# A change to a kernel

A Trainium2 kernel in Tile for eight cores. Each change is traced through the code before it is run; then its result is given, and at the end why.

## The inputs

From the reference program:

~~~python
D_MODEL = 2048
BATCH = 1
SEQ = 512
DEPTH = 1
CHUNK = 64
HEAD_DIM = 128
N_HEADS_SB = 8
N_HEADS_FOX = 8
W_SB = N_HEADS_SB * HEAD_DIM
W_FOX = N_HEADS_FOX * HEAD_DIM
MIX_WIDTH = W_SB + W_FOX
IN_COLS = 3 * W_SB + 3 * W_FOX + N_HEADS_FOX
D_FF = 4 * D_MODEL
Q_BLOCK = 128
EPS = 1e-6
kernel_name = "hybrid_stickbreaking_fox_block"
_drawn_inputs = setup_float32
def setup_float32(seed: int = 0) -> dict:
    key = jax.random.key(0)
    ks = jax.random.split(key, 12)
    f32 = jnp.float32
    x = jax.random.normal(ks[0], (BATCH, SEQ, D_MODEL), f32)
    g_attn = 1.0 + 0.05 * jax.random.normal(ks[1], (DEPTH, D_MODEL), f32)
    w_in = jax.random.normal(ks[2], (DEPTH, D_MODEL, IN_COLS), f32) * D_MODEL ** -0.5
    b_f = jax.random.uniform(ks[3], (DEPTH, N_HEADS_FOX), f32, 1.0, 4.0)
    g_out_sb = 1.0 + 0.05 * jax.random.normal(ks[4], (DEPTH, W_SB), f32)
    g_out_fox = 1.0 + 0.05 * jax.random.normal(ks[5], (DEPTH, W_FOX), f32)
    w_out = jax.random.normal(ks[6], (DEPTH, MIX_WIDTH, D_MODEL), f32) * MIX_WIDTH ** -0.5
    g_mlp = 1.0 + 0.05 * jax.random.normal(ks[7], (DEPTH, D_MODEL), f32)
    w_up = jax.random.normal(ks[8], (DEPTH, D_MODEL, D_FF), f32) * D_MODEL ** -0.5
    w_down = jax.random.normal(ks[9], (DEPTH, D_FF, D_MODEL), f32) * D_FF ** -0.5
    g_final = 1.0 + 0.05 * jax.random.normal(ks[10], (D_MODEL,), f32)
    return {"x": x, "g_attn": g_attn, "w_in": w_in, "b_f": b_f,
            "g_out_sb": g_out_sb, "g_out_fox": g_out_fox, "w_out": w_out,
            "g_mlp": g_mlp, "w_up": w_up, "w_down": w_down, "g_final": g_final}
def setup_float32(seed=0):
    import zlib
    import numpy as np
    out = dict(_drawn_inputs(seed))
    spreads = {}
    factors = {}
    for name, (base, spread) in spreads.items():
        noise = np.random.default_rng([zlib.crc32(name.encode()), seed]).standard_normal(out[name].shape)
        drawn = base * np.exp(spread * noise) if base else spread * noise
        out[name] = __import__('jax').numpy.asarray(drawn.astype(out[name].dtype))
    for name, factor in factors.items():
        out[name] = (out[name] * factor).astype(out[name].dtype)
    return out
def setup_inputs():
    return {k: jnp.asarray(v).astype(jnp.bfloat16) for k, v in setup_float32(0).items()}
~~~

## The kernel

This version passes the check below.

~~~python
import numpy as np
from concourse import mybir, bass
BF = mybir.dt.bfloat16
F32 = mybir.dt.float32
ACT = mybir.ActivationFunctionType
OP = mybir.AluOpType
AX = mybir.AxisListType
EPS = 1e-6
SCALE = 128 ** -0.5
BIG = -1.0e30
def input_shard_spec():
    a = ("core_a", "core_b", "hbm")
    return {"w_up": (None, None, a), "w_down": (None, a, None)}
def kernel(tc, ins, outs):
    nc = tc.nc
    x, w_in, w_out = ins["x"], ins["w_in"], ins["w_out"]
    w_up, w_down = ins["w_up"], ins["w_down"]
    out = outs[0]
    G8 = [list(range(8))]
    sp_pid = nc.sync.partition_id()
    tab = np.zeros((128, 32), np.float32)
    for p in range(128):
        tab[p, p % 16] = 1.0
        tab[p, 16 + p // 8] = 1.0
    tab_d = nc.inline_tensor(tab)
    from contextlib import ExitStack
    es = ExitStack()
    with es:
        cp = es.enter_context(tc.sbuf_pool(name="cp", bufs=1))
        wp = es.enter_context(tc.sbuf_pool(name="wp", bufs=1))
        rp = es.enter_context(tc.sbuf_pool(name="rp", bufs=1))
        sp = es.enter_context(tc.sbuf_pool(name="sp", bufs=2))
        pp = es.enter_context(tc.psum_pool(name="pp", bufs=1))
        def ps(shape, dt=F32):
            return pp.tile(shape, dt, tag="mm", name="mm", bufs=3)
        def pz(shape, dt=F32):
            return pp.tile(shape, dt, tag="pz", name="pz", bufs=3)
        def pt_(shape, dt=F32):
            return pp.tile(shape, dt, tag="pt", name="pt", bufs=2)
        nc.scalar.preload_act_table_set("natural_log_exp_and_others")
        es.enter_context(tc.manual_schedule(engines={mybir.EngineType.PE}))
        early = tc.sbuf_pool(name="early", bufs=1)
        ep = early.__enter__()
        xt = []
        for i in range(4):
            xt.append(ep.tile([128, 2048], BF, name=f"x{i}"))
        def load_x(i):
            nc.sync.dma_start(out=xt[i][:], in_=x[0, i * 128:(i + 1) * 128, :])
        def load_w(dst, col, n=128):
            nc.sync.dma_start(
                out=dst,
                in_=w_in[0, :, bass.ds(sp_pid * n + col, n)].rearrange("(k p) c -> p k c", p=128))
        wq_s = ep.tile([128, 16, 128], BF, name="wq_s")
        wk_s = ep.tile([128, 16, 128], BF, name="wk_s")
        wq_f = ep.tile([128, 16, 128], BF, name="wq_f")
        wk_f = ep.tile([128, 16, 128], BF, name="wk_f")
        wv = ep.tile([128, 16, 257], BF, name="wv")
        load_x(0)
        grow = cp.tile([34, 128], BF, name="grow")
        nc.sync.dma_start(out=grow[0:16, :], in_=ins["g_attn"][0].rearrange("(k p) -> k p", p=128))
        load_x(1)
        load_w(wq_s[:], 0)
        load_x(2)
        load_x(3)
        load_w(wk_s[:], 1024)
        load_w(wv[:, :, 0:128], 2048)
        load_w(wv[:, :, 128:256], 5120)
        load_w(wv[:, :, 256:257], 6144, 1)
        load_w(wq_f[:], 3072)
        load_w(wk_f[:], 4096)
        nc.sync.dma_start(out=grow[16:32, :], in_=ins["g_mlp"][0].rearrange("(k p) -> k p", p=128))
        nc.sync.dma_start(out=grow[32:33, :], in_=ins["g_out_sb"][0:1, bass.ds(sp_pid * 128, 128)])
        nc.sync.dma_start(out=grow[33:34, :], in_=ins["g_out_fox"][0:1, bass.ds(sp_pid * 128, 128)])
        bfr = cp.tile([128, 1], BF, name="bfr")
        nc.sync.dma_start(out=bfr[:], in_=ins["b_f"][0, bass.ds(sp_pid, 1)].partition_broadcast(128))
        tabs = cp.tile([128, 32], F32, name="tabs")
        nc.sync.dma_start(out=tabs[:], in_=tab_d[:])
        wo = wp.tile([128, 2, 2048], BF, name="wo")
        nc.sync.dma_start(out=wo[:, 0, :], in_=w_out[0, bass.ds(sp_pid * 128, 128), :])
        nc.sync.dma_start(out=wo[:, 1, :], in_=w_out[0, bass.ds(sp_pid * 128 + 1024, 128), :])
        xres = []
        for b in range(4):
            t = cp.tile([128, 256], BF, name=f"xres{b}")
            nc.sync.dma_start(out=t[:], in_=x[0, bass.ds(sp_pid * 16 + b * 128, 16), :]
                              .rearrange("t (c d) -> (t c) d", c=8))
            xres.append(t)
        gfin = cp.tile([128, 256], BF, name="gfin")
        nc.sync.dma_start(out=gfin[:], in_=ins["g_final"][:].rearrange("(c d) -> c d", c=8)
                          .unsqueeze(0).to_broadcast([16, 8, 256]))
        wu = []
        for c in range(4):
            t = wp.tile([128, 16, 256], BF, name=f"wu{c}")
            nc.sync.dma_start(out=t[:], in_=w_up[0, :, c * 256:(c + 1) * 256].rearrange("(k p) c -> p k c", p=128))
            wu.append(t)
        g = nc.gpsimd
        ones = cp.tile([128, 512], BF, name="ones")
        g.memset(ones[:], 1.0)
        ident = cp.tile([128, 128], BF, name="ident")
        g.affine_select(out=ident[:], in_=ones[:, 0:128], pattern=[[-1, 128]], compare_op=OP.is_equal,
                        fill=0.0, base=0, channel_multiplier=1)
        epsb = cp.tile([128, 1], F32, name="epsb")
        g.memset(epsb[:], EPS)
        zer = cp.tile([128, 512], BF, name="zer")
        g.memset(zer[:], 0.0)
        nones = cp.tile([128, 512], BF, name="nones")
        g.memset(nones[:], -1.0)
        negm = cp.tile([128, 2, 256], BF, name="negm")
        g.affine_select(out=negm[:], in_=zer[:].rearrange("p (a b) -> p a b", a=2), pattern=[[-128, 2], [1, 256]],
                        compare_op=OP.is_gt, fill=BIG, base=0, channel_multiplier=-1)
        ntri = cp.tile([128, 128], BF, name="ntri")
        g.affine_select(out=ntri[:], in_=nones[:, 0:128], pattern=[[-1, 128]], compare_op=OP.is_ge,
                        fill=0.0, base=0, channel_multiplier=1)
        ntx = cp.tile([128, 512], BF, name="ntx")
        g.affine_select(out=ntx[:], in_=nones[:], pattern=[[1, 512]], compare_op=OP.is_ge,
                        fill=0.0, base=0, channel_multiplier=-1)
        mq = cp.tile([128, 128], BF, name="mq")
        g.affine_select(out=mq[:], in_=zer[:, 0:128], pattern=[[-1, 128]], compare_op=OP.is_ge,
                        fill=BIG, base=0, channel_multiplier=1)
        sel = cp.tile([128, 8, 16, 8], BF, name="sel")
        g.memset(sel[:], 0.0)
        for c in range(8):
            g.tensor_copy(sel[:, c, :, c], tabs[:, 0:16])
        gsum = cp.tile([128, 16, 8], F32, name="gsum")
        g.tensor_copy(gsum[:], tabs[:, 16:32].unsqueeze(2).to_broadcast([128, 16, 8]))
        bf32 = cp.tile([128, 1], F32, name="bf32")
        g.tensor_copy(bf32[:], bfr[:])
        gT = cp.tile([128, 16], F32, name="gT")
        gp = pt_([128, 64], BF)
        nc.tensor.transpose(gp[:, 0:16], grow[0:16, :], ident[0:16, 0:16])
        nc.vector.tensor_copy(gT[:], gp[:, 0:16])
        hT = [ep.tile([128, 16, 256], BF, name=f"hT{h}") for h in range(2)]
        def rstd_of(ss, n):
            lnv = sp.tile([128, 1], F32, tag="lnv", name="lnv", bufs=4)
            nc.scalar.activation(lnv[:], ss, ACT.Ln, bias=epsb[:], scale=1.0 / n)
            r = sp.tile([128, 1], F32, tag="rstd", name="rstd", bufs=4)
            nc.scalar.activation(r[:], lnv[:], ACT.Exp, scale=-0.5)
            return r
        def norm_block(i):
            junk = sp.tile([128, 2048], BF, tag="junk", name="junk", bufs=1)
            ss = sp.tile([128, 1], F32, tag="ss", name="ss", bufs=4)
            if i % 2 == 0:
                nc.scalar.activation(junk[:], xt[i][:], ACT.Square, accum_out=ss[:])
            else:
                nc.vector.scalar_tensor_tensor(out=junk[:], in0=xt[i][:], scalar=1.0, in1=xt[i][:],
                                               op0=OP.mult, op1=OP.mult, accum_out=ss[:])
            r = rstd_of(ss[:], 2048.0)
            nc.vector.tensor_scalar(out=xt[i][:], in0=xt[i][:], scalar1=r[:], scalar2=None, op0=OP.mult)
            h, b = i // 2, i % 2
            for kq in range(2):
                tp = ps([128, 8, 128], BF)
                for k in range(8):
                    kk = kq * 8 + k
                    nc.tensor.transpose(tp[:, k, :], xt[i][:, kk * 128:(kk + 1) * 128], ident[:])
                nc.vector.tensor_tensor(
                    out=hT[h][:, kq * 8:(kq + 1) * 8, b * 128:(b + 1) * 128], in0=tp[:],
                    in1=gT[:, kq * 8:(kq + 1) * 8].unsqueeze(2).to_broadcast([128, 8, 128]), op=OP.mult)
        gT2 = cp.tile([128, 18], F32, name="gT2")
        def gains2():
            gp2 = pt_([128, 64], BF)
            nc.tensor.transpose(gp2[:, 0:34], grow[:, :], ident[0:34, 0:34])
            nc.vector.tensor_copy(gT2[:], gp2[:, 16:34])
        qs = cp.tile([128, 512], BF, name="qs")
        ks = cp.tile([128, 512], BF, name="ks")
        qf = cp.tile([128, 512], BF, name="qf")
        kf = cp.tile([128, 512], BF, name="kf")
        vs = [cp.tile([128, 128], BF, name=f"vs{i}") for i in range(4)]
        vf = [cp.tile([128, 128], BF, name=f"vf{i}") for i in range(4)]
        fl = [cp.tile([128, 2], F32, name=f"fl{h}") for h in range(2)]
        def qkv_t(dst, w, h, scale, eng):
            p = ps([128, 256])
            for k in range(16):
                nc.tensor.matmul(p[:], lhsT=w[:, k, :], rhs=hT[h][:, k, :], start=(k == 0), stop=(k == 15))
            d = dst[:, h * 256:(h + 1) * 256]
            if eng == "a":
                nc.scalar.activation(d, p[:], ACT.Copy, scale=scale)
            else:
                nc.vector.tensor_scalar(out=d, in0=p[:], scalar1=scale, scalar2=None, op0=OP.mult)
        def qkv_v(i):
            h, b = i // 2, i % 2
            p = ps([128, 257])
            for k in range(16):
                nc.tensor.matmul(p[:], lhsT=hT[h][:, k, b * 128:(b + 1) * 128], rhs=wv[:, k, :],
                                 start=(k == 0), stop=(k == 15))
            nc.vector.tensor_copy(vs[i][:], p[:, 0:128])
            nc.scalar.activation(vf[i][:], p[:, 128:256], ACT.Copy)
            nc.vector.tensor_scalar(out=fl[h][:, b:b + 1], in0=p[:, 256:257], scalar1=bf32[:], scalar2=None, op0=OP.add)
        lfb = {}
        def gates(h):
            ab = sp.tile([128, 2], F32, tag="g_ab", name="g_ab")
            nc.scalar.activation(ab[:], fl[h][:], ACT.Abs)
            e = sp.tile([128, 2], F32, tag="g_e", name="g_e")
            nc.scalar.activation(e[:], ab[:], ACT.Exp, scale=-1.0)
            l = sp.tile([128, 2], F32, tag="g_l", name="g_l")
            nc.scalar.activation(l[:], e[:], ACT.Ln, bias=1.0)
            lf = sp.tile([128, 2], F32, tag="g_lf", name="g_lf")
            nc.vector.scalar_tensor_tensor(out=lf[:], in0=fl[h][:], scalar=0.0, in1=l[:], op0=OP.min, op1=OP.subtract)
            hib = sp.tile([128, 2], BF, tag="g_hi", name="g_hi")
            nc.vector.tensor_copy(hib[:], lf[:])
            lo = sp.tile([128, 2], F32, tag="g_lo", name="g_lo")
            nc.vector.tensor_tensor(out=lo[:], in0=lf[:], in1=hib[:], op=OP.subtract)
            for b in range(2):
                i = 2 * h + b
                th = cp.tile([128, 128], BF, name=f"lfh{i}")
                tl = cp.tile([128, 128], BF, name=f"lfl{i}")
                nc.vector.tensor_scalar(out=th[:], in0=ones[:, 0:128], scalar1=lf[:, b:b + 1], scalar2=None, op0=OP.mult)
                nc.vector.tensor_scalar(out=tl[:], in0=ones[:, 0:128], scalar1=lo[:, b:b + 1], scalar2=None, op0=OP.mult)
                lfb[i] = (th, tl)
        mixT = [cp.tile([128, 2, 128], BF, name=f"mixT{i}") for i in range(4)]
        def head_out(i, head, o, rs):
            junk = sp.tile([128, 128], BF, tag="hj", name="hj")
            ss = sp.tile([128, 1], F32, tag="hss", name="hss", bufs=4)
            if rs is None:
                nc.scalar.activation(junk[:], o[:], ACT.Square, accum_out=ss[:])
            else:
                nc.scalar.activation(junk[:], o[:], ACT.Square, scale=rs[:], accum_out=ss[:])
            r = rstd_of(ss[:], 128.0)
            on = sp.tile([128, 128], BF, tag="on", name="on", bufs=4)
            if rs is None:
                nc.vector.tensor_scalar(out=on[:], in0=o[:], scalar1=r[:], scalar2=None, op0=OP.mult)
            else:
                nc.vector.tensor_scalar(out=on[:], in0=o[:], scalar1=r[:], scalar2=rs[:], op0=OP.mult, op1=OP.mult)
            yield
            tp = pt_([128, 128], BF)
            nc.tensor.transpose(tp[:], on[:], ident[:])
            nc.vector.tensor_scalar(out=mixT[i][:, head, :], in0=tp[:], scalar1=gT2[:, 16 + head:17 + head],
                                    scalar2=None, op0=OP.mult)
        def sb(h):
            n2 = h + 1
            q = qs[:, h * 256:(h + 1) * 256]
            zp, hi, lo = [], [], []
            for jp in range(n2):
                z = pz([128, 2, 256])
                nc.tensor.matmul(z[:], lhsT=ident[:],
                                 rhs=(negm[:] if jp == h else zer[:].rearrange("p (a b) -> p a b", a=2)),
                                 start=True, stop=True)
                for jj in range(2):
                    j = 2 * jp + jj
                    nc.tensor.matmul(z[:, jj, :], lhsT=ks[:, j * 128:(j + 1) * 128], rhs=q, start=False, stop=True,
                                     skip_group_check=True)
                zp.append(z)
            for jp in reversed(range(n2)):
                z = zp[jp]
                ab = sp.tile([128, 2, 256], F32, tag="ab", name="ab")
                nc.scalar.activation(ab[:], z[:], ACT.Abs)
                nc.scalar.activation(ab[:], ab[:], ACT.Exp, scale=-1.0)
                nc.scalar.activation(ab[:], ab[:], ACT.Ln, bias=1.0)
                s = sp.tile([128, 2, 256], F32, tag="spl", name="spl")
                nc.vector.scalar_tensor_tensor(out=s[:], in0=z[:], scalar=0.0, in1=ab[:], op0=OP.max, op1=OP.add)
                th = sp.tile([128, 2, 256], BF, tag="sphi", name="sphi", bufs=3)
                nc.vector.tensor_copy(th[:], s[:])
                tl = sp.tile([128, 2, 256], BF, tag="splo", name="splo", bufs=3)
                nc.vector.tensor_tensor(out=tl[:], in0=s[:], in1=th[:], op=OP.subtract)
                hi.insert(0, th)
                lo.insert(0, tl)
            yield
            aT = [None] * n2
            for jp in reversed(range(n2)):
                z = zp[jp]
                for jj in range(2):
                    j = 2 * jp + jj
                    seq = [(jq, t) for jq in range(j, 2 * n2) for t in (hi, lo)]
                    for n, (jq, t) in enumerate(seq):
                        nc.tensor.matmul(z[:, jj, :], lhsT=(ntri[:] if jq == j else nones[:, 0:128]),
                                         rhs=t[jq // 2][:, jq % 2, :], start=False, stop=True,
                                         skip_group_check=True)
                a = sp.tile([128, 2, 256], BF, tag="aT", name="aT", bufs=3)
                nc.scalar.activation(a[:], z[:], ACT.Exp)
                aT[jp] = a
            yield
            gens = []
            for b in range(2):
                i = 2 * h + b
                o = pt_([128, 128])
                for j in range(i + 1):
                    nc.tensor.matmul(o[:], lhsT=aT[j // 2][:, j % 2, b * 128:(b + 1) * 128], rhs=vs[j][:],
                                     start=(j == 0), stop=(j == i))
                gn = head_out(i, 0, o, None)
                next(gn)
                gens.append(gn)
            yield
            for gn in gens:
                fin_gen(gn)
        def fox(i):
            nk = (i + 1) * 128
            z = pz([128, 512])
            nc.tensor.matmul(z[:, 0:nk], lhsT=qf[:, i * 128:(i + 1) * 128], rhs=kf[:, 0:nk], start=True, stop=True)
            for j in range(i + 1):
                for t in range(2):
                    nc.tensor.matmul(z[:, j * 128:nk], lhsT=lfb[j][t][:], rhs=ntx[:, 0:nk - j * 128],
                                     start=False, stop=True, skip_group_check=True)
            nc.tensor.matmul(z[:, i * 128:nk], lhsT=ident[:], rhs=mq[:], start=False, stop=True, skip_group_check=True)
            nm = sp.tile([128, 1], F32, tag="nm", name="nm")
            nc.vector.tensor_reduce(out=nm[:], in_=z[:, 0:nk], axis=AX.X, op=OP.max, negate=True)
            p = sp.tile([128, 512], BF, tag="pf", name="pf")
            s = sp.tile([128, 1], F32, tag="psm", name="psm")
            nc.scalar.activation(p[:, 0:nk], z[:, 0:nk], ACT.Exp, bias=nm[:], accum_out=s[:])
            rs = sp.tile([128, 1], F32, tag="prs", name="prs")
            nc.vector.reciprocal(rs[:], s[:])
            yield
            tp = pt_([128, 4, 128], BF)
            for j in range(i + 1):
                nc.tensor.transpose(tp[:, j, :], p[:, j * 128:(j + 1) * 128], ident[:])
            pT = sp.tile([128, 4, 128], BF, tag="pT", name="pT")
            nc.vector.tensor_copy(pT[:, 0:i + 1, :], tp[:, 0:i + 1, :])
            yield
            o = pt_([128, 128])
            for j in range(i + 1):
                nc.tensor.matmul(o[:], lhsT=pT[:, j, :], rhs=vf[j][:], start=(j == 0), stop=(j == i))
            gn = head_out(i, 1, o, rs)
            next(gn)
            yield
            fin_gen(gn)
        def fin_gen(gn):
            for _ in gn:
                pass
        rcv = [rp.tile([128, 2048], BF, name=f"rcv{b}") for b in range(4)]
        hh = [rp.tile([128, 2, 8, 16, 16], BF, name=f"hh{h}") for h in range(2)]
        x1 = [cp.tile([128, 256], F32, name=f"x1_{b}") for b in range(4)]
        r2 = [cp.tile([128, 1], F32, name=f"r2_{b}") for b in range(4)]
        def a2a(cc, sem, dst, src):
            inc = cc.remote_dma_broadcast_einops(dst[:], src[:], remote_sem=sem, rearrange="R (S t) f -> S (R t) f")
            cc.wait_inc(sem, inc, acquire=[dst[:]])
        def evac4(pt, banks):
            for c in range(4):
                if c % 2 == 0:
                    nc.scalar.activation(pt[:, c * 512:(c + 1) * 512], banks[c][:], ACT.Copy)
                else:
                    nc.vector.tensor_copy(pt[:, c * 512:(c + 1) * 512], banks[c][:])
        def outproj(cc, i):
            banks = []
            for c in range(4):
                p = ps([128, 512])
                for hd in range(2):
                    nc.tensor.matmul(p[:], lhsT=mixT[i][:, hd, :], rhs=wo[:, hd, c * 512:(c + 1) * 512],
                                     start=(hd == 0), stop=(hd == 1))
                banks.append(p)
            pt = sp.tile([128, 2048], BF, tag="part", name="part", bufs=2)
            evac4(pt, banks)
            a2a(cc, cc.sems[i], rcv[i], pt)
        def sum8(rc):
            y = pz([128, 256])
            for c in range(8):
                nc.tensor.matmul(y[:], lhsT=sel[:, c, :, :], rhs=rc[:, c * 256:(c + 1) * 256], start=(c == 0), stop=(c == 7))
            return y
        def gsq(src):
            junk = sp.tile([128, 256], BF, tag="j2", name="j2")
            ss = sp.tile([128, 1], F32, tag="ss2", name="ss2")
            nc.scalar.activation(junk[:], src, ACT.Square, accum_out=ss[:])
            gs = pt_([128, 1])
            nc.tensor.matmul(gs[:], lhsT=gsum[:].rearrange("p a b -> p (a b)"), rhs=ss[:], start=True, stop=True)
            return gs
        def mid(cc, i):
            h, b = i // 2, i % 2
            y = sum8(rcv[i])
            nc.vector.tensor_tensor(out=x1[i][:], in0=y[:], in1=xres[i][:], op=OP.add)
            xb = sp.tile([128, 256], BF, tag="xb", name="xb")
            nc.scalar.activation(xb[:], x1[i][:], ACT.Copy)
            tp = pt_([128, 2, 128], BF)
            for hf in range(2):
                nc.tensor.transpose(tp[:, hf, :], xb[:, hf * 128:(hf + 1) * 128], ident[:])
            xs = sp.tile([128, 16, 16], BF, tag="xs", name="xs")
            nc.vector.tensor_tensor(
                out=xs[:].rearrange("p (c a) t -> p a t c", a=2),
                in0=tp[:].rearrange("p a (t c) -> p a t c", c=8),
                in1=gT2[:, 0:16].rearrange("p (c a) -> p a c", a=2).unsqueeze(2).to_broadcast([128, 2, 16, 8]),
                op=OP.mult)
            inc = cc.remote_dma_broadcast_einops(hh[h][:, b].rearrange("p r k t -> p r (k t)"),
                                                 xs[:].rearrange("p k t -> p (k t)"),
                                                 remote_sem=cc.sems[4 + i], repeat="R p f -> S p R f")
            cc.wait_inc(cc.sems[4 + i], inc, acquire=[hh[h][:, b].rearrange("p r k t -> p r (k t)")])
            gs = gsq(x1[i][:])
            v = sp.tile([128, 1], F32, tag="v2", name="v2")
            nc.vector.tensor_scalar(out=v[:], in0=gs[:], scalar1=1.0 / 2048, scalar2=EPS, op0=OP.mult, op1=OP.add)
            nc.vector.reciprocal(r2[i][:], v[:])
        def up(h):
            u = []
            for f in range(8):
                p = ps([128, 256])
                for k in range(16):
                    nc.tensor.matmul(p[:], lhsT=wu[f // 2][:, k, (f % 2) * 128:(f % 2 + 1) * 128],
                                     rhs=hh[h][:, :, :, k, :], start=(k == 0), stop=(k == 15))
                r = sp.tile([128, 256], BF, tag="ur", name="ur", bufs=3)
                nc.scalar.activation(r[:], p[:], ACT.Relu)
                t = sp.tile([128, 256], BF, tag="u", name="u", bufs=12)
                nc.vector.tensor_tensor(out=t[:], in0=r[:], in1=r[:], op=OP.mult)
                u.append(t)
            return u
        def down(cc, i, u, rcv2):
            b = i % 2
            banks = []
            for c in range(4):
                p = ps([128, 512])
                for f in range(8):
                    nc.tensor.matmul(p[:], lhsT=u[f][:, b * 128:(b + 1) * 128], rhs=wd[f // 2][:, f % 2, c * 512:(c + 1) * 512],
                                     start=(f == 0), stop=(f == 7))
                banks.append(p)
            pt = sp.tile([128, 2048], BF, tag="part", name="part", bufs=2)
            evac4(pt, banks)
            a2a(cc, cc.sems[i], rcv2[i], pt)
        def final(cc, i, rcv2, fin):
            y = sum8(rcv2[i])
            xo = sp.tile([128, 256], F32, tag="xo", name="xo")
            nc.vector.scalar_tensor_tensor(out=xo[:], in0=y[:], scalar=r2[i][:], in1=x1[i][:], op0=OP.mult, op1=OP.add)
            gs = gsq(xo[:])
            r = rstd_of(gs[:], 2048.0)
            fo = sp.tile([128, 256], BF, tag="fo", name="fo")
            nc.vector.scalar_tensor_tensor(out=fo[:], in0=xo[:], scalar=r[:], in1=gfin[:], op0=OP.mult, op1=OP.mult)
            inc = cc.remote_dma_broadcast_einops(fin[i][:], fo[:], remote_sem=cc.sems[4 + i], repeat="R p f -> S p R f")
            cc.wait_inc(cc.sems[4 + i], inc, acquire=[fin[i][:]])
            nc.sync.dma_start(
                out=out[0, i * 128:(i + 1) * 128, :].rearrange("(r t) (c d) -> (t c) r d", r=8, c=8),
                in_=fin[i][:])
        with tc.collective(replica_groups=G8, shared_outs=[t[:] for t in rcv] + [t[:] for t in hh], sems=8) as cc:
            norm_block(0)
            norm_block(1)
            qkv_t(qs, wq_s, 0, SCALE, "a")
            norm_block(2)
            norm_block(3)
            gains2()
            qkv_t(qs, wq_s, 1, SCALE, "a")
            qkv_t(ks, wk_s, 0, 1.0, "v")
            s0 = sb(0)
            next(s0)
            qkv_t(ks, wk_s, 1, 1.0, "v")
            s1 = sb(1)
            next(s1)
            qkv_v(0)
            qkv_v(1)
            gates(0)
            next(s0)
            qkv_v(2)
            next(s1)
            qkv_v(3)
            gates(1)
            next(s0)
            qkv_t(qf, wq_f, 0, SCALE, "a")
            next(s1)
            fin_gen(s0)
            qkv_t(kf, wk_f, 0, 1.0, "v")
            fin_gen(s1)
            f0, f1 = fox(0), fox(1)
            qkv_t(qf, wq_f, 1, SCALE, "a")
            next(f0)
            next(f1)
            qkv_t(kf, wk_f, 1, 1.0, "v")
            next(f0)
            next(f1)
            f2, f3 = fox(2), fox(3)
            next(f2)
            next(f0)
            next(f1)
            next(f3)
            fin_gen(f0)
            fin_gen(f1)
            next(f2)
            outproj(cc, 0)
            next(f3)
            next(f2)
            outproj(cc, 1)
            next(f3)
            fin_gen(f2)
            fin_gen(f3)
            mid(cc, 0)
            outproj(cc, 2)
            mid(cc, 1)
            outproj(cc, 3)
            mid(cc, 2)
            mid(cc, 3)
        early.__exit__(None, None, None)
        lp = es.enter_context(tc.sbuf_pool(name="lp", bufs=1))
        wd = []
        for c in range(4):
            t = lp.tile([128, 2, 2048], BF, name=f"wd{c}")
            nc.sync.dma_start(out=t[:], in_=w_down[0, c * 256:(c + 1) * 256, :].rearrange("(k p) c -> p k c", p=128))
            wd.append(t)
        rcv2 = rcv
        fin = [lp.tile([128, 8, 256], BF, name=f"fin{b}") for b in range(4)]
        with tc.collective(replica_groups=G8, shared_outs=[t[:] for t in rcv2] + [t[:] for t in fin], sems=8) as cc:
            u0 = up(0)
            down(cc, 0, u0, rcv2)
            down(cc, 1, u0, rcv2)
            u1 = up(1)
            final(cc, 0, rcv2, fin)
            final(cc, 1, rcv2, fin)
            down(cc, 2, u1, rcv2)
            down(cc, 3, u1, rcv2)
            final(cc, 2, rcv2, fin)
            final(cc, 3, rcv2, fin)
~~~

## The check

Each version is built for the chip and then run in the instruction-level simulator with its race detector on. The run must end, and the outputs must be finite and agree with the reference within bounds. A version can fail by a data race, a semaphore race, a deadlock, NaN or inf, wrong values, a read of memory that it has not written, or a refusal by the build. The simulator fills memory that was never written with NaN and refuses most reads of bytes that still belong to an earlier tile. Tile gives a tile its slot at its first write; tiles of one tag take their slots in the order in which the code first writes them, while other ready work may be reordered; a deadlock over slots is found when the kernel is built.

## Change 1, to the kernel above

~~~diff
--- before.py
+++ after.py
@@ -63,16 +63,16 @@
         load_x(2)
         load_x(3)
         load_w(wk_s[:], 1024)
-        load_w(wv[:, :, 0:128], 2048)
-        load_w(wv[:, :, 128:256], 5120)
-        load_w(wv[:, :, 256:257], 6144, 1)
-        load_w(wq_f[:], 3072)
-        load_w(wk_f[:], 4096)
         nc.sync.dma_start(out=grow[16:32, :], in_=ins["g_mlp"][0].rearrange("(k p) -> k p", p=128))
         nc.sync.dma_start(out=grow[32:33, :], in_=ins["g_out_sb"][0:1, bass.ds(sp_pid * 128, 128)])
         nc.sync.dma_start(out=grow[33:34, :], in_=ins["g_out_fox"][0:1, bass.ds(sp_pid * 128, 128)])
         bfr = cp.tile([128, 1], BF, name="bfr")
         nc.sync.dma_start(out=bfr[:], in_=ins["b_f"][0, bass.ds(sp_pid, 1)].partition_broadcast(128))
+        load_w(wq_f[:], 3072)
+        load_w(wk_f[:], 4096)
+        load_w(wv[:, :, 0:128], 2048)
+        load_w(wv[:, :, 128:256], 5120)
+        load_w(wv[:, :, 256:257], 6144, 1)
         tabs = cp.tile([128, 32], F32, name="tabs")
         nc.sync.dma_start(out=tabs[:], in_=tab_d[:])
         wo = wp.tile([128, 2, 2048], BF, name="wo")
@@ -97,6 +97,11 @@
         g.memset(ones[:], 1.0)
         ident = cp.tile([128, 128], BF, name="ident")
         g.affine_select(out=ident[:], in_=ones[:, 0:128], pattern=[[-1, 128]], compare_op=OP.is_equal,
+                        fill=0.0, base=0, channel_multiplier=1)
+        onesf = cp.tile([128, 128], F32, name="onesf")
+        g.memset(onesf[:], 1.0)
+        identf = cp.tile([128, 128], F32, name="identf")
+        g.affine_select(out=identf[:], in_=onesf[:], pattern=[[-1, 128]], compare_op=OP.is_equal,
                         fill=0.0, base=0, channel_multiplier=1)
         epsb = cp.tile([128, 1], F32, name="epsb")
         g.memset(epsb[:], EPS)
@@ -135,16 +140,10 @@
             r = sp.tile([128, 1], F32, tag="rstd", name="rstd", bufs=4)
             nc.scalar.activation(r[:], lnv[:], ACT.Exp, scale=-0.5)
             return r
+        rr = [None] * 4
+        rb = cp.tile([128, 512], F32, name="rb")
+        rbs = cp.tile([128, 512], F32, name="rbs")
         def norm_block(i):
-            junk = sp.tile([128, 2048], BF, tag="junk", name="junk", bufs=1)
-            ss = sp.tile([128, 1], F32, tag="ss", name="ss", bufs=4)
-            if i % 2 == 0:
-                nc.scalar.activation(junk[:], xt[i][:], ACT.Square, accum_out=ss[:])
-            else:
-                nc.vector.scalar_tensor_tensor(out=junk[:], in0=xt[i][:], scalar=1.0, in1=xt[i][:],
-                                               op0=OP.mult, op1=OP.mult, accum_out=ss[:])
-            r = rstd_of(ss[:], 2048.0)
-            nc.vector.tensor_scalar(out=xt[i][:], in0=xt[i][:], scalar1=r[:], scalar2=None, op0=OP.mult)
             h, b = i // 2, i % 2
             for kq in range(2):
                 tp = ps([128, 8, 128], BF)
@@ -154,6 +153,21 @@
                 nc.vector.tensor_tensor(
                     out=hT[h][:, kq * 8:(kq + 1) * 8, b * 128:(b + 1) * 128], in0=tp[:],
                     in1=gT[:, kq * 8:(kq + 1) * 8].unsqueeze(2).to_broadcast([128, 8, 128]), op=OP.mult)
+            junk = sp.tile([128, 2048], BF, tag="part", name="part", bufs=2)
+            ss = sp.tile([128, 1], F32, tag="ss", name="ss", bufs=4)
+            nc.scalar.activation(junk[:], xt[i][:], ACT.Square, accum_out=ss[:])
+            lnv = sp.tile([128, 1], F32, tag="lnv", name="lnv", bufs=4)
+            nc.scalar.activation(lnv[:], ss[:], ACT.Ln, bias=epsb[:], scale=1.0 / 2048)
+            r = cp.tile([128, 1], F32, name=f"rr{i}")
+            nc.scalar.activation(r[:], lnv[:], ACT.Exp, scale=-0.5)
+            rr[i] = r
+        def norm_bcast(i):
+            dg = sp.tile([128, 128], F32, tag="dg", name="dg")
+            nc.vector.tensor_scalar(out=dg[:], in0=identf[:], scalar1=rr[i][:], scalar2=None, op0=OP.mult)
+            p = pt_([128, 128])
+            nc.tensor.matmul(p[:], lhsT=onesf[:], rhs=dg[:], start=True, stop=True)
+            nc.vector.tensor_copy(rb[:, i * 128:(i + 1) * 128], p[:])
+            nc.vector.tensor_scalar(out=rbs[:, i * 128:(i + 1) * 128], in0=p[:], scalar1=SCALE, scalar2=None, op0=OP.mult)
         gT2 = cp.tile([128, 18], F32, name="gT2")
         def gains2():
             gp2 = pt_([128, 64], BF)
@@ -166,24 +180,25 @@
         vs = [cp.tile([128, 128], BF, name=f"vs{i}") for i in range(4)]
         vf = [cp.tile([128, 128], BF, name=f"vf{i}") for i in range(4)]
         fl = [cp.tile([128, 2], F32, name=f"fl{h}") for h in range(2)]
-        def qkv_t(dst, w, h, scale, eng):
+        def qkv_t(dst, w, h, sc, pre=None):
             p = ps([128, 256])
             for k in range(16):
                 nc.tensor.matmul(p[:], lhsT=w[:, k, :], rhs=hT[h][:, k, :], start=(k == 0), stop=(k == 15))
-            d = dst[:, h * 256:(h + 1) * 256]
-            if eng == "a":
-                nc.scalar.activation(d, p[:], ACT.Copy, scale=scale)
-            else:
-                nc.vector.tensor_scalar(out=d, in0=p[:], scalar1=scale, scalar2=None, op0=OP.mult)
+            if pre is not None:
+                for i in pre:
+                    norm_bcast(i)
+            nc.vector.tensor_tensor(out=dst[:, h * 256:(h + 1) * 256], in0=p[:],
+                                    in1=(rbs if sc else rb)[:, h * 256:(h + 1) * 256], op=OP.mult)
         def qkv_v(i):
             h, b = i // 2, i % 2
             p = ps([128, 257])
             for k in range(16):
                 nc.tensor.matmul(p[:], lhsT=hT[h][:, k, b * 128:(b + 1) * 128], rhs=wv[:, k, :],
                                  start=(k == 0), stop=(k == 15))
-            nc.vector.tensor_copy(vs[i][:], p[:, 0:128])
-            nc.scalar.activation(vf[i][:], p[:, 128:256], ACT.Copy)
-            nc.vector.tensor_scalar(out=fl[h][:, b:b + 1], in0=p[:, 256:257], scalar1=bf32[:], scalar2=None, op0=OP.add)
+            nc.vector.tensor_scalar(out=fl[h][:, b:b + 1], in0=p[:, 256:257], scalar1=rr[i][:], scalar2=bf32[:],
+                                    op0=OP.mult, op1=OP.add)
+            nc.vector.tensor_scalar(out=vs[i][:], in0=p[:, 0:128], scalar1=rr[i][:], scalar2=None, op0=OP.mult)
+            nc.scalar.activation(vf[i][:], p[:, 128:256], ACT.Copy, scale=rr[i][:])
         lfb = {}
         def gates(h):
             ab = sp.tile([128, 2], F32, tag="g_ab", name="g_ab")
@@ -354,7 +369,8 @@
             y = sum8(rcv[i])
             nc.vector.tensor_tensor(out=x1[i][:], in0=y[:], in1=xres[i][:], op=OP.add)
             xb = sp.tile([128, 256], BF, tag="xb", name="xb")
-            nc.scalar.activation(xb[:], x1[i][:], ACT.Copy)
+            nc.vector.tensor_copy(xb[:], x1[i][:])
+            yield
             tp = pt_([128, 2, 128], BF)
             for hf in range(2):
                 nc.tensor.transpose(tp[:, hf, :], xb[:, hf * 128:(hf + 1) * 128], ident[:])
@@ -368,12 +384,12 @@
                                                  xs[:].rearrange("p k t -> p (k t)"),
                                                  remote_sem=cc.sems[4 + i], repeat="R p f -> S p R f")
             cc.wait_inc(cc.sems[4 + i], inc, acquire=[hh[h][:, b].rearrange("p r k t -> p r (k t)")])
+            yield
             gs = gsq(x1[i][:])
             v = sp.tile([128, 1], F32, tag="v2", name="v2")
             nc.vector.tensor_scalar(out=v[:], in0=gs[:], scalar1=1.0 / 2048, scalar2=EPS, op0=OP.mult, op1=OP.add)
             nc.vector.reciprocal(r2[i][:], v[:])
-        def up(h):
-            u = []
+        def up(h, u):
             for f in range(8):
                 p = ps([128, 256])
                 for k in range(16):
@@ -384,7 +400,7 @@
                 t = sp.tile([128, 256], BF, tag="u", name="u", bufs=12)
                 nc.vector.tensor_tensor(out=t[:], in0=r[:], in1=r[:], op=OP.mult)
                 u.append(t)
-            return u
+                yield
         def down(cc, i, u, rcv2):
             b = i % 2
             banks = []
@@ -401,6 +417,7 @@
             y = sum8(rcv2[i])
             xo = sp.tile([128, 256], F32, tag="xo", name="xo")
             nc.vector.scalar_tensor_tensor(out=xo[:], in0=y[:], scalar=r2[i][:], in1=x1[i][:], op0=OP.mult, op1=OP.add)
+            yield
             gs = gsq(xo[:])
             r = rstd_of(gs[:], 2048.0)
             fo = sp.tile([128, 256], BF, tag="fo", name="fo")
@@ -413,59 +430,74 @@
         with tc.collective(replica_groups=G8, shared_outs=[t[:] for t in rcv] + [t[:] for t in hh], sems=8) as cc:
             norm_block(0)
             norm_block(1)
-            qkv_t(qs, wq_s, 0, SCALE, "a")
+            qkv_t(qs, wq_s, 0, 1, (0, 1))
             norm_block(2)
             norm_block(3)
+            qkv_t(qs, wq_s, 1, 1, (2, 3))
             gains2()
-            qkv_t(qs, wq_s, 1, SCALE, "a")
-            qkv_t(ks, wk_s, 0, 1.0, "v")
+            qkv_t(ks, wk_s, 0, 0)
             s0 = sb(0)
+            qkv_t(ks, wk_s, 1, 0)
             next(s0)
-            qkv_t(ks, wk_s, 1, 1.0, "v")
             s1 = sb(1)
+            qkv_t(qf, wq_f, 0, 1)
             next(s1)
+            next(s0)
+            qkv_t(qf, wq_f, 1, 1)
+            qkv_t(kf, wk_f, 0, 0)
+            next(s1)
+            qkv_t(kf, wk_f, 1, 0)
             qkv_v(0)
             qkv_v(1)
             gates(0)
             next(s0)
+            f0, f1, f2, f3 = [fox(i) for i in range(4)]
             qkv_v(2)
-            next(s1)
+            next(f0)
+            next(f1)
+            fin_gen(s0)
             qkv_v(3)
             gates(1)
-            next(s0)
-            qkv_t(qf, wq_f, 0, SCALE, "a")
-            next(s1)
-            fin_gen(s0)
-            qkv_t(kf, wk_f, 0, 1.0, "v")
-            fin_gen(s1)
-            f0, f1 = fox(0), fox(1)
-            qkv_t(qf, wq_f, 1, SCALE, "a")
             next(f0)
             next(f1)
-            qkv_t(kf, wk_f, 1, 1.0, "v")
+            next(s1)
             next(f0)
             next(f1)
-            f2, f3 = fox(2), fox(3)
             next(f2)
-            next(f0)
-            next(f1)
             next(f3)
             fin_gen(f0)
             fin_gen(f1)
+            fin_gen(s1)
+            outproj(cc, 0)
             next(f2)
-            outproj(cc, 0)
             next(f3)
+            outproj(cc, 1)
             next(f2)
-            outproj(cc, 1)
             next(f3)
+            m0, m1, m2, m3 = [mid(cc, i) for i in range(4)]
+            next(m0)
             fin_gen(f2)
             fin_gen(f3)
-            mid(cc, 0)
             outproj(cc, 2)
-            mid(cc, 1)
+            next(m0)
+            next(m1)
             outproj(cc, 3)
-            mid(cc, 2)
-            mid(cc, 3)
+            next(m1)
+            fin_gen(m0)
+            fin_gen(m1)
+            u0 = []
+            g0 = up(0, u0)
+            next(g0)
+            next(m2)
+            next(g0)
+            next(m2)
+            next(m3)
+            next(g0)
+            next(m3)
+            fin_gen(m2)
+            next(g0)
+            fin_gen(m3)
+            fin_gen(g0)
         early.__exit__(None, None, None)
         lp = es.enter_context(tc.sbuf_pool(name="lp", bufs=1))
         wd = []
@@ -476,13 +508,20 @@
         rcv2 = rcv
         fin = [lp.tile([128, 8, 256], BF, name=f"fin{b}") for b in range(4)]
         with tc.collective(replica_groups=G8, shared_outs=[t[:] for t in rcv2] + [t[:] for t in fin], sems=8) as cc:
-            u0 = up(0)
             down(cc, 0, u0, rcv2)
             down(cc, 1, u0, rcv2)
-            u1 = up(1)
-            final(cc, 0, rcv2, fin)
-            final(cc, 1, rcv2, fin)
+            u1 = []
+            g1 = up(1, u1)
+            e0, e1, e2, e3 = [final(cc, i, rcv2, fin) for i in range(4)]
+            next(g1)
+            next(e0)
+            next(g1)
+            fin_gen(e0)
+            next(e1)
+            next(g1)
+            fin_gen(e1)
+            fin_gen(g1)
             down(cc, 2, u1, rcv2)
             down(cc, 3, u1, rcv2)
-            final(cc, 2, rcv2, fin)
-            final(cc, 3, rcv2, fin)
+            fin_gen(e2)
+            fin_gen(e3)
~~~

### Trace

1. Hunks in diff order.
- DMA issue order: `wv`, `wq_f`, `wk_f` after the `grow` rows and `bfr`.
- New `onesf`, `identf` (F32 [128,128], 512 B each).
- `rr`, and `rb` and `rbs` (2048 B each). `norm_block` no longer scales `xt[i]`; its junk moves to tag `part`; `rr{i}` goes to `cp`.
- `norm_bcast`: tag `dg`, one `pt` bank, an fp32 matmul.
- `qkv_t` multiplies by `rb`/`rbs`; `qkv_v` scales by `rr[i]`.
- `mid`, `up`, `final` become generators; the `xb` copy moves from ACT to DVE.
- Main sequence reordered; `up(0)` runs in the first collective.

2. DMA hunk. Destinations are the same slices, each written once. `gains2` reads all 34 rows of `grow`, filled by four tracked loads. Only issue time changes.

3. Is the deferred norm the same mathematics? `hT` holds x·g in [feature, token] form. The matmul `lhsT=onesf[:], rhs=dg[:]` gives out[m,n] = sum over k of 1·ident[k,n]·rr[k] = rr[n] on every partition m, so `rb[:, i*128+n]` is token n's rstd. `qkv_t` output is [feature, token], hence a multiply along the free axis is right. `qkv_v` output is [token, feature], where `scalar1=rr[i][:]` per partition is right. The gate is p·rr + b_f, with the bias unscaled. `sc` is 1 in all four q calls and 0 in all four k calls, so SCALE enters once. The values agree up to bf16 rounding.

4. Who writes `rb` before its first read? `qkv_t(qs, wq_s, 0, 1, (0, 1))` writes columns 0..255 through two `norm_bcast` calls ahead of its own multiply; `(2, 3)` fills 256..511. `qkv_t(ks, wk_s, 0, 0)` follows both. `rr[i]` is set in `norm_block(i)`, always earlier. In the first call the mm slot `p` stays live while two `pt` tiles are used; `norm_bcast` needs no mm slot, so nothing circular forms.

5. Operand legality. `tensor_tensor(in0=p, in1=rb)` has a single PSUM input. `norm_bcast` reads PSUM `p` with one tensor input. Both operands of the new matmul are F32, 128 moving columns, 512 B of a 2 KiB bank. `qkv_v` uses two pointer scalars, both F32, and the Trainium skill requires exactly that they share a dtype. ACT Copy with `scale=rr[i][:]`: the skill allows scale as a per-partition operand. All operands start at partition 0, so no quadrant mismatch arises. The new memset and affine_select on GpSimd touch SBUF only.

6. Space, bytes per partition, small tiles rounded to 32.
- `cp` before: grow 256, bfr 32, tabs 128, xres 2048, gfin 512, ones 1024, ident 256, epsb 32, zer/nones/negm 3072, ntri 256, ntx 1024, mq 256, sel 2048, gsum 512, bf32 32, gT 64, gT2 96, q/k 4096, vs/vf 2048, fl 64, lfh/lfl 2048, mixT 2048, x1 4096, r2 128 = 26176. New 1024+4096+128 gives 31424.
- `wp` 8192+32768 = 40960. `rp` 16384+16384 = 32768.
- `sp`: small columns (lnv, rstd, ss, hss, g_*, nm, psm, prs, ss2, v2) 1152, hj 512, on 1024, ab+spl 8192, sphi+splo+aT 9216, pf+pT 4096, part 8192, j2 1024, xb 1024, xs 1024, ur 1536, u 6144, xo 2048, fo 1024, dg 1024 = 47232.
- `early`: 16384+16384+8224+16384 = 57376.

Total 209760 against about 208 KiB: about 3,100 spare. The passing code stood at 207584 by the same count. `lp` needs 49152, less than `early`. It fits by this count; unlisted reservations are not visible here.

7. `pz` (3 slots). `next(s0)` takes 1, `next(s1)` takes 2: full. The second `next(s0)` and second `next(s1)` end in Exp and release all three without needing a fourth. `fox` first steps come later, each freed by its own Exp. `next(m0)` takes one after f2 and f3 have finished theirs. No PE instruction waits on a slot whose release lies behind it.

8. SBUF tags under the new order. `sphi`/`splo` 3: s0 one, s1 two, exactly full. `aT` 3: s0's one lives to its third step, s1's two are written meanwhile: three. `pf`, `prs`, `pT` 2: f0 and f1 finish step 3 before f2's first step. `on` 4: s0's pair is consumed by `fin_gen(s0)`; then s1's two, f0's one and f1's one make four, all drained before f2's third step. `pt` 2: each `o` is freed by ACT and DVE reads, independent of later PE work.

9. Do generator steps land on data that exists? `next(f0)` and `next(f1)` need lfb 0 and 1 (`gates(0)` before) and all of `qf`, `kf` (before). Third `next(s0)` reads vs 0,1 after `qkv_v(0)`, `(1)`. Third `next(s1)` reads vs 0..3 after `qkv_v(3)`. `next(f2)`, `next(f3)` follow `gates(1)`. `outproj(0)` follows `fin_gen(s0)`, `fin_gen(f0)`; `outproj(1)` has s0's b=1 and f1; `outproj(2)`, `(3)` have s1, f2, f3. No mixT slot is read unwritten.

10. Could `up(0)` read `hh[0]` before remote data lands? Its first matmul reads both b halves. m0 has had two steps and a finish, m1 likewise, before `next(g0)`; each second step ends in `cc.wait_inc(..., acquire=[hh[h][:, b]...])`. m2 and m3 receive into `hh[1]`, not read until `up(1)`. Each `mid` gets two `next` calls and `fin_gen`, so every `r2[i]` is written.

11. Cross-core order: sends go outproj 0, 1, 2, m0, outproj 3, m1, m2, m3 on all eight cores, and each depends only on earlier receipts. Semaphores 0..3 and 4..7 still get one exchange apiece per collective.

12. `u` tag, 12 slots: u0 fills 8; g0 is stepped four times then drained, so `down` sees eight entries. u1's first four take free slots; the rest wait on `down(1)`, issued ahead on PE. e0 and e1 get one step then finish; e2, e3 are drained whole. `xo` 2 suffices.

13. `rcv` reuse: the mids that read it precede the second collective, which names it in `shared_outs`. How readiness is signalled is not printed, but readers end in the same collective as before.

14. Weighing: no fault followed to failure. The riskiest new access is `up(0)`'s read of `hh[0]`, closed by m0's and m1's `wait_inc`, each with its `acquire`. The thinnest margin is SBUF at about 3,100 bytes. The version is expected to pass.

Verdict before the run: it passes the check (chance of passing: 84 in 100).

### Result

The version passed the check.

## Why change 1 passed

A near version read memory that it had not written, or went out of bounds:

~~~text
concourse.bass_interp.WorkerFailure: Worker process crashed during simulation: 1 (exit code 1), 2 (exit code 1), 3 (exit code 1), 4 (exit code 1), 5 (exit code 1), 6 (exit code 1), 7 (exit code 1), 8 (exit code 1)
Worker 1 raised RuntimeError: Attempt to read data for sbuf tensor rbs_215 (id: 46) accessed memory that's uninitialized
(The other workers' errors are in this exception's `raised`, and on stderr.)
~~~

From that version to this one:

~~~diff
--- before.py
+++ after.py
@@ -181,8 +181,11 @@
         vf = [cp.tile([128, 128], BF, name=f"vf{i}") for i in range(4)]
         fl = [cp.tile([128, 2], F32, name=f"fl{h}") for h in range(2)]
-        def qkv_t(dst, w, h, sc):
+        def qkv_t(dst, w, h, sc, pre=None):
             p = ps([128, 256])
             for k in range(16):
                 nc.tensor.matmul(p[:], lhsT=w[:, k, :], rhs=hT[h][:, k, :], start=(k == 0), stop=(k == 15))
+            if pre is not None:
+                for i in pre:
+                    norm_bcast(i)
             nc.vector.tensor_tensor(out=dst[:, h * 256:(h + 1) * 256], in0=p[:],
                                     in1=(rbs if sc else rb)[:, h * 256:(h + 1) * 256], op=OP.mult)
@@ -428,13 +431,9 @@
             norm_block(0)
             norm_block(1)
-            qkv_t(qs, wq_s, 0, 1)
-            norm_bcast(0)
-            norm_bcast(1)
+            qkv_t(qs, wq_s, 0, 1, (0, 1))
             norm_block(2)
             norm_block(3)
-            qkv_t(qs, wq_s, 1, 1)
+            qkv_t(qs, wq_s, 1, 1, (2, 3))
             gains2()
-            norm_bcast(2)
-            norm_bcast(3)
             qkv_t(ks, wk_s, 0, 0)
             s0 = sb(0)
~~~

Dropping the scaling of `xt[i]` makes `rb` and `rbs` the only carriers of the norm for q and k. The place most easily broken is therefore the first `qkv_t`: its last instruction reads `rbs` columns 0 to 255, which nothing writes before `norm_bcast(0)` and `norm_bcast(1)`. In this version `for i in pre: norm_bcast(i)` stands inside `qkv_t`, after the 16 matmuls and ahead of the `tensor_tensor`. So `(0, 1)` fills columns 0 to 255 and `(2, 3)` fills 256 to 511 before each first read. Later q and k calls find all columns written.

The near version called `qkv_t(qs, wq_s, 0, 1)` first and `norm_bcast(0)`, `norm_bcast(1)` after it. Its first read of `rbs` thus preceded every write in code order. Dependencies follow that order, so the later write could not feed the read. The message names `rbs_215` as uninitialized. Only the `tensor_tensor` in `qkv_t` reads `rbs`, and in the near version both `qs` calls read their columns before any write of them; the message does not say which of the two calls it met.

The deciding rule comes from the code's order and the check's stated rule on unwritten memory: the bytes of a tile that a `tensor_tensor` reads must be written by earlier code than that read.

Other risks also close: `acquire=` on `hh[0]` holds the reads of `up(0)`, and the slots of `pz`, `on` and `u` suffice.

On a chip. No chip run of this version is shown, and a pass in the simulator leaves that open.

The trace in hindsight. The forecast was right. Step 4 decided it: it asked who writes `rb` before its first read and found the `norm_bcast` calls ahead of the multiply, the very difference from the near version.

Step 6 is false at "1152": the listed small columns hold 38 slots (16 of the four-buffer tags, 12 of `g_*`, 6 of `nm`, `psm`, `prs`, 4 of `ss2`, `v2`), so 1216 bytes. By its method `sp` is 47296, the total 209824, the spare about 3,000, the earlier kernel 207648.

Step 9 is false at "all of `qf`, `kf`": `fox(0)` and `fox(1)` read only columns 0 to 255.

Step 13 rested on unprinted readiness signalling. The result settles, for the check, that the space suffices and no race was reported.

To carry over. When a change moves a scale factor out of the data into a separately built tile, find the first instruction that reads the tile and confirm that the code writes exactly those columns before it.
